# On-chip copy feeding the float32r side of the in-kernel transpose comparison, in the down-projection tail

A Trainium2 kernel in Tile, reviewed for correctness before it was run.

## The reference

~~~python
import jax, jax.numpy as jnp
from jax import lax
import numpy as np
D_MODEL = 1024
BATCH = 1
SEQ = 1024
DEPTH = 1
MIX_WIDTH = D_MODEL
ATT_WIDTH = MIX_WIDTH // 2
GMLP_WIDTH = MIX_WIDTH - ATT_WIDTH
ATT_HEAD_DIM = 64
N_ATT_HEADS = ATT_WIDTH // ATT_HEAD_DIM
N_GMLP_GROUPS = 8
GMLP_GROUP_DIM = GMLP_WIDTH // N_GMLP_GROUPS
CHUNK = 128
Q_BLOCK = 128
D_FF = 2816
CONV_WIDTH = 3
EPS = 1e-6
Q_END = ATT_WIDTH
K_END = 2 * ATT_WIDTH
V_END = 3 * ATT_WIDTH
U_END = V_END + GMLP_WIDTH
G_END = U_END + GMLP_WIDTH
IN_COLS = G_END + N_ATT_HEADS
kernel_name = "fox_gmlp_convffn_hybrid"
def rmsnorm(x, gain):
    xf = x.astype(jnp.float32)
    y = xf * lax.rsqrt(jnp.mean(xf * xf, axis=-1, keepdims=True) + EPS)
    return y.astype(x.dtype) * gain
def forgetting_attention(q, k, v, log_f):
    B, S, H, Dh = q.shape
    nb = S // Q_BLOCK
    c = jnp.cumsum(log_f, axis=1)
    c_k = c.transpose(0, 2, 1)[:, :, None, :]
    key_pos = jnp.arange(S)
    qb = q.reshape(B, nb, Q_BLOCK, H, Dh).transpose(1, 0, 2, 3, 4)
    cb = c.reshape(B, nb, Q_BLOCK, H).transpose(1, 0, 3, 2)
    pb = key_pos.reshape(nb, Q_BLOCK)
    scale = Dh ** -0.5
    def block(args):
        qi, ci, pi = args
        logits = jnp.einsum('bqhd,bkhd->bhqk', qi, k).astype(jnp.float32) * scale
        logits = logits + ci[..., None] - c_k
        causal = pi[:, None] >= key_pos[None, :]
        logits = jnp.where(causal, logits, -jnp.inf)
        p = jax.nn.softmax(logits, axis=-1).astype(v.dtype)
        return jnp.einsum('bhqk,bkhd->bqhd', p, v)
    out = lax.map(block, (qb, cb, pb))
    return out.transpose(1, 0, 2, 3, 4).reshape(B, S, H * Dh)
def chunked_spatial_gating(u, vg, v_gain, w_s, b_s):
    B, S, G, Dg = u.shape
    nc = S // CHUNK
    vg = rmsnorm(vg, v_gain.reshape(G, Dg))
    vc = vg.reshape(B, nc, CHUNK, G, Dg)
    w = w_s * jnp.tril(jnp.ones((CHUNK, CHUNK), dtype=w_s.dtype))
    mixed = jnp.einsum('gij,bnjgd->bnigd', w, vc) + b_s.T[None, None, :, :, None]
    return (u * mixed.reshape(B, S, G, Dg)).reshape(B, S, G * Dg)
def conv_ffn(x, w_up, conv_w, conv_b, w_down):
    h = x @ w_up
    h = lax.conv_general_dilated(
        h, conv_w[:, None, :], window_strides=(1,),
        padding=[(CONV_WIDTH - 1, 0)],
        dimension_numbers=('NWC', 'WIO', 'NWC'),
        feature_group_count=h.shape[-1]) + conv_b
    a, g = jnp.split(h, 2, axis=-1)
    return (jax.nn.silu(g) * a) @ w_down
def setup_inputs(seed: int = 0) -> dict:
    key = jax.random.key(seed)
    ks = jax.random.split(key, 16)
    f32 = jnp.float32
    x = jax.random.normal(ks[0], (BATCH, SEQ, D_MODEL), f32)
    norm_mix_g = 1.0 + 0.02 * jax.random.normal(ks[1], (DEPTH, D_MODEL), f32)
    w_in = jax.random.normal(ks[2], (DEPTH, D_MODEL, IN_COLS), f32) * D_MODEL ** -0.5
    b_forget = 2.0 + 0.5 * jax.random.normal(ks[3], (DEPTH, N_ATT_HEADS), f32)
    gmlp_norm_g = 1.0 + 0.02 * jax.random.normal(ks[4], (DEPTH, GMLP_WIDTH), f32)
    w_spatial = jax.random.normal(ks[5], (DEPTH, N_GMLP_GROUPS, CHUNK, CHUNK), f32) * CHUNK ** -0.5
    b_spatial = 1.0 + 0.1 * jax.random.normal(ks[6], (DEPTH, N_GMLP_GROUPS, CHUNK), f32)
    w_out = jax.random.normal(ks[7], (DEPTH, MIX_WIDTH, D_MODEL), f32) * MIX_WIDTH ** -0.5
    norm_ffn_g = 1.0 + 0.02 * jax.random.normal(ks[8], (DEPTH, D_MODEL), f32)
    w_up = jax.random.normal(ks[9], (DEPTH, D_MODEL, 2 * D_FF), f32) * D_MODEL ** -0.5
    conv_w = jax.random.normal(ks[10], (DEPTH, CONV_WIDTH, 2 * D_FF), f32) * CONV_WIDTH ** -0.5
    conv_b = 0.01 * jax.random.normal(ks[11], (DEPTH, 2 * D_FF), f32)
    w_down = jax.random.normal(ks[12], (DEPTH, D_FF, D_MODEL), f32) * D_FF ** -0.5
    norm_final_g = 1.0 + 0.02 * jax.random.normal(ks[13], (D_MODEL,), f32)
    return {"x": x, "norm_mix_g": norm_mix_g, "w_in": w_in, "b_forget": b_forget,
            "gmlp_norm_g": gmlp_norm_g, "w_spatial": w_spatial, "b_spatial": b_spatial,
            "w_out": w_out, "norm_ffn_g": norm_ffn_g, "w_up": w_up, "conv_w": conv_w,
            "conv_b": conv_b, "w_down": w_down, "norm_final_g": norm_final_g}
def reference(x, norm_mix_g, w_in, b_forget, gmlp_norm_g, w_spatial, b_spatial,
              w_out, norm_ffn_g, w_up, conv_w, conv_b, w_down, norm_final_g):
    B, S, _ = x.shape
    h = x
    for layer in range(DEPTH):
        xn = rmsnorm(h, norm_mix_g[layer])
        proj = xn @ w_in[layer]
        q = proj[..., :Q_END].reshape(B, S, N_ATT_HEADS, ATT_HEAD_DIM)
        k = proj[..., Q_END:K_END].reshape(B, S, N_ATT_HEADS, ATT_HEAD_DIM)
        v = proj[..., K_END:V_END].reshape(B, S, N_ATT_HEADS, ATT_HEAD_DIM)
        log_f = jax.nn.log_sigmoid(
            (proj[..., G_END:] + b_forget[layer]).astype(jnp.float32))
        att = forgetting_attention(q, k, v, log_f)
        uv = jax.nn.gelu(proj[..., V_END:G_END])
        u = uv[..., :GMLP_WIDTH].reshape(B, S, N_GMLP_GROUPS, GMLP_GROUP_DIM)
        vg = uv[..., GMLP_WIDTH:].reshape(B, S, N_GMLP_GROUPS, GMLP_GROUP_DIM)
        sg = chunked_spatial_gating(u, vg, gmlp_norm_g[layer], w_spatial[layer], b_spatial[layer])
        mix = jnp.concatenate([att, sg], axis=-1)
        h = h + mix @ w_out[layer]
        h = h + conv_ffn(rmsnorm(h, norm_ffn_g[layer]), w_up[layer], conv_w[layer],
                         conv_b[layer], w_down[layer])
    return rmsnorm(h, norm_final_g)
_drawn_inputs = setup_inputs
def setup_inputs(seed=0):
    import zlib
    import numpy as np
    out = dict(_drawn_inputs(seed))
    spreads = {}
    factors = {'norm_mix_g': 3.543,
     'gmlp_norm_g': 8.0,
     'norm_ffn_g': 4.552,
     'conv_b': 22.153,
     'norm_final_g': 7.537}
    for name, (base, spread) in spreads.items():
        noise = np.random.default_rng([zlib.crc32(name.encode()), seed]).standard_normal(out[name].shape)
        drawn = base * np.exp(spread * noise) if base else spread * noise
        out[name] = __import__('jax').numpy.asarray(drawn.astype(out[name].dtype))
    for name, factor in factors.items():
        out[name] = (out[name] * factor).astype(out[name].dtype)
    return out
~~~

## The kernel before

This version passed the check below.

Parts that the change does not touch are left out, as marked.

~~~python
from contextlib import ExitStack
import concourse.bass as bass
import concourse.tile as tile
from concourse import mybir
from concourse.masks import make_identity
from concourse._compat import with_exitstack
F32 = mybir.dt.float32
F32R = mybir.dt.float32r
BF16 = mybir.dt.bfloat16
AF = mybir.ActivationFunctionType
ALU = mybir.AluOpType
AX = mybir.AxisListType
P = 128
EPS = 1e-6
BIG = 3.0e38
MASK = -1.0e30
NFF = 22
WARM = 8
FILLS = {(-1, j): 1 for j in (6, 4, 2)} | {(h, s): 1 for h in range(6) for s in ((0, 2, 4) if h == 0 else (2, 4))}
FCFG = ("b", 4, 4)
UPPER = (4, 5, 6, 7, 8, 13, 14, 15)
C_G1, C_BS, C_CW = 0, 8, 16
C_CB = C_CW + 44 * 3
C_N = C_CB + 44
class Line:
    def __init__(self, eng, tc):
        self.eng, self.tc, self.on, self.last = eng, tc, False, None
    def __getattr__(self, name):
        f = getattr(self.eng, name)
        if not self.on:
            if self.last is None:
                return f
            floor = self.last
            def behind(*args, **kw):
                r = f(*args, **kw)
                after(self.tc, r, floor)
                return r
            return behind
        def call(*args, **kw):
            r = f(*args, **kw)
            if self.last is not None:
                after(self.tc, r, self.last)
            self.last = r
            return r
        return call
def after(tc, later, earlier):
    tc.add_manual_dep(later.ins, earlier.ins.name, mybir.DependencyInfo(
        mybir.DependencyClass.NoSync, mybir.DependencyReason.DATA), reason="order")
def waits(tc, later, earlier):
    tc.add_manual_dep(later.ins, earlier.ins.name, mybir.DependencyInfo(
        mybir.DependencyClass.Sync, mybir.DependencyReason.DATA), reason="wait")
@with_exitstack
def block_kernel(ctx: ExitStack, tc: tile.TileContext, xT, xtok, wuv, wuh, wv0, wva, wvk, wvl, wqk, cpk, bfv,
                 ggain, g2r, gfr, wsp, woa, wos, wup, wdn, out):
    nc = tc.nc
    act, dve, pool, pe, sp = Line(nc.scalar, tc), Line(nc.vector, tc), Line(nc.gpsimd, tc), nc.tensor, nc.sync
    cst = ctx.enter_context(tc.tile_pool(name="cst", bufs=1))
    sml = ctx.enter_context(tc.tile_pool(name="sml", bufs=4))
    base = ctx.enter_context(tc.tile_pool(name="mid", bufs=1))
    early = tc.alloc_tile_pool(name="early", bufs=1)
    raws = tc.alloc_tile_pool(name="raws", bufs=1, side="right")
    late = tc.alloc_tile_pool(name="late", bufs=1, side="right")
    drm = ctx.enter_context(tc.tile_pool(name="drm", bufs=1, space=bass.MemoryType.DRAM))
    FILL = FILLS
    FTAG, FB, BB = FCFG
    psa = tc.alloc_tile_pool(name="psa", bufs=4, space=bass.MemoryType.PSUM)
    uid = [0]
    def nm(s):
        uid[0] += 1
        return f"{s}_{uid[0]}"
    BUFS = {"x1": 4, "x2": 2, "t3": 1, "t2": 1, "t01": 1, "V": 4, "H": 4, "wy": 2, "gg": 2,
            "pt": 3, "G": 4, "A": 2, "whl": 4, "raw": 4}
    LATE = ("A", "G", "whl", "pt")
    def sb(tag, shape, dt=F32):
        return (base if tag == "x1" else raws if tag == "raw" else late if tag in LATE else early).tile(shape, dt, tag=tag, bufs=BUFS[tag], name=nm(tag))
    def bank():
        return psa.tile([P, 512], F32, tag="b", bufs=BB, name=nm("pb"))
    def fbank():
        return psa.tile([P, 512], F32, tag=FTAG, bufs=FB, name=nm("pf"))
    def sbank():
        return psa.tile([P, 512], F32, tag="s", name=nm("ps"))
    def f32(ap):
        return ap.bitcast(F32)
    cp = cst.tile([P, C_N], F32, name="cp")
    g1 = cst.tile([P, 8], F32, name="g1")
    act.dma_start(out=g1, in_=cpk[:, C_G1:C_G1 + 8])
    bs = cp[:, C_BS:C_BS + 8]
    eps = cst.tile([P, 1], F32, name="eps")
    one = cst.tile([P, 1], F32, name="one")
    lim = cst.tile([P, 1], F32, name="lim")
    dve.memset(eps, EPS)
    warm = sb("gg", [P, 512], BF16)
    dve.memset(warm, 0.0)
    act.activation(lim, eps, AF.Copy)
    wps = sbank()
    for _ in range(WARM):
        pe.matmul(wps, warm[:, 0:P], warm, start=True, stop=True)
    dve.memset(one, 1.0)
    dve.memset(lim, BIG)
    ident = cst.tile([P, P], F32, name="ident")
    make_identity(nc, ident)
    maskb = cst.tile([P, P], BF16, name="maskb")
    pool.memset(maskb, 0.0)
    pool.affine_select(out=maskb, in_=maskb, pattern=[[-1, P]], compare_op=ALU.is_ge,
                       fill=MASK, base=0, channel_multiplier=1)
    pad = cst.tile([P, 17], F32, name="pad")
    dve.memset(pad, 0.0)
    zf = cst.tile([P, 8, 17], F32, name="zf")
    rstd1 = cst.tile([P, 8], F32, name="rstd1")
    ss1 = cst.tile([P, 8], F32, name="ss1")
    qd = drm.tile([8, 2, 64, 1024], F32, name="qd")
    kd = drm.tile([8, 2, 64, 1024], F32, name="kd")
    rbd = drm.tile([8, P], F32, name="rbd")
    ncr = drm.tile([9, 1024], F32, name="ncr")
    ncd = drm.tile([4, 9, 1024], F32, name="ncd")
    vd = drm.tile([P, 1024], F32, name="vd")
    vx = drm.tile([3, P, 1024], F32, name="vx")
    vu = drm.tile([2, P, 4, 256], F32, name="vu")
    hpd = drm.tile([8, P, 1024], F32, name="hpd")
    h2d = drm.tile([8, P, 1024], F32, name="h2d")
    hx = drm.tile([NFF // 2, 8, P, 512], F32, name="hx")
    rsd = drm.tile([8, 8, P], F32, name="rsd")
    def split_w(src, hl, hi_eng="act", lo_eng="dve"):
        h, l = hl
        if hi_eng == "act":
            cast[:] = [act.copy(h, src)]
        elif hi_eng == "pool":
            pool.tensor_copy(h, src)
        else:
            dve.tensor_copy(h, src)
        eng = dve if lo_eng == "dve" else pool
        return eng.tensor_tensor(out=l, in0=src, in1=f32(h), op=ALU.subtract)
    gates, cast = {}, []
# ... lines 134 to 145 left out
    RAW = {n: [sb(t, [P, 2, 512]) for t in tags] for n, tags in (
        ("x21", ("V", "V")), ("x11", ("H", "H")), ("x22", ("x1", "x2")), ("x12", ("t3", "t2")))}
    XS = {n: xset(tags) for n, tags in (("B11", ("V", "V")), ("T2", ("H", "H")), ("B21", ("x1", "x2")))}
# ... lines 149 to 159 left out
    RTAG = ("wy", "wy", "whl", "whl", "whl", "whl")
    rn = [0]
    def ring(dt=F32R, n=512):
        rn[0] += 1
        return sb(RTAG[(rn[0] - 1) % 6], [P, 2, n], dt)
    def psq(tag):
        return psa.tile([P, 512], F32, tag="s" if tag in "ab" else "b", bufs=4, name=nm("q" + tag))
# ... lines 167 to 205 left out
    def tsplit(src, gate=None, n=512, tag=None):
# ... lines 207 to 211 left out
        return w
    def tmul(banks, w, n, k, first, apart=False, ms_=range(4), own=True):
        ops = [(m, c) for m in ms_ for c in range(3)]
        for m, c in sorted(ops, key=lambda o: (o[0] // 2, o[1])) if apart else ops:
            ms = slice(m * P, (m + 1) * P)
            xi, wi = ((0, 0), (0, 1), (1, 0))[c]
            pe.matmul(banks[m], xs(n, xi, k)[:, ms], w[:, wi, :], start=(first and k == 0 and c == 0 and (own or m % 2 == 0)),
                      stop=(k == 3 and c == 2), skip_group_check=True)
    def tprod(banks, src, n, first):
        for k in range(4):
            tmul(banks, tsplit(src(k)), n, k, first)
    def gelu(t, tt):
        act.activation(t, t, AF.Gelu_apprx_tanh, scale=rstd1[:, tt:tt + 1])
    B = [bank() for _ in range(4)]
    S = [sbank() for _ in range(4)]
# ... lines 227 to 242 left out
    for j in range(2):
        dve.tensor_tensor(out=tmp[j][0], in0=RAW["x11"][j], in1=RAW["x12"][j], op=ALU.subtract)
    def half(banks):
        return [b[:, 0:264] for b in banks]
    def low_w(i, k):
        return tsplit(wl[:, k, i, :] if k < 3 else wl3[i], n=264)
    def copies(banks, dst, gate=None):
        t = ring(F32).rearrange("p a c -> p (a c)")
        for m in range(4):
            act.copy(t[:, m * 256:m * 256 + 256], banks[m][:, 0:256])
            if gate is not None:
                act.copy(zf[:, 4 * gate + m, 0:8], banks[m][:, 256:264])
        sp.dma_start(out=dst, in_=t)
    def t2_of(j):
# ... lines 257 to 304 left out
    B, S = S, B
# ... lines 306 to 342 left out
    gms = cst.tile([P, 64], F32, name="gms")
# ... lines 344 to 406 left out
    S = [bank() for _ in range(4)]
# ... lines 408 to 422 left out
    for k in (1, 2, 3):
        low(w4[k], o1[k])
    pe.transpose(S[0][0:8, 384:512], rstd1, ident)
    S2 = [sbank() for _ in range(4)]
    for k in range(4):
        tmul(half(S2), w4[k], "B22", k, True)
    def product(ps, w, n, first):
        c = 0
        for k in range(4):
            ks = slice(k * P, (k + 1) * P)
            for wi, xi in ((0, 0), (0, 1), (1, 0)):
                pe.matmul(ps, w[:, wi, ks], xs(n, xi, k), start=(first and c == 0), stop=(c == 11),
                          skip_group_check=True)
                c += 1
    class Weights:
# ... lines 438 to 443 left out
        def split(self, *names):
            for n in names:
                self.w[n] = tsplit(self.src[n])
        def sums(self, eng=pool, part=3):
            a11, a21, a22 = self.a[:, 0, :], self.b[:, 0, :], self.b[:, 1, :]
            if part & 2:
# ... lines 450 to 453 left out
            if part & 1:
                eng.tensor_tensor(out=a21, in0=a21, in1=a22, op=ALU.add)
                self.src["S1"] = a21
        def last_sum(self, eng=pool):
            a12 = self.a[:, 1, :]
            eng.tensor_tensor(out=a12, in0=self.src["S2"], in1=a12, op=ALU.add)
            self.src["S4"] = a12
    W = [Weights(0)]
# ... lines 462 to 486 left out
    def forget():
# ... lines 488 to 493 left out
        act.copy(ones, one128)
        dve.scalar_tensor_tensor(out=tri, in0=maskb, scalar=0.0, in1=ident, op0=ALU.is_lt, op1=ALU.add)
        return c, r
    def forget_sums(c, r):
# ... lines 498 to 514 left out
        for o, m in ((64, tri), (128, ones)):
            pe.matmul(ps[:, o:o + 64], m, lh, start=True, stop=False)
            pe.matmul(ps[:, o:o + 64], m, ll, start=False, stop=True)
        whole, run = v3(ps[:, 128:192]), v3(e)
        dve.memset(run[:, :, 0:1], 0.0)
# ... lines 520 to 524 left out
        yield
        pe.transpose(ps[0:72, 192:320], c[:, 136:208], ident)
        rows = c[0:72, 272:400]
        act.activation(rows, ps[0:72, 192:320], AF.Copy, scale=-1.0)
# ... lines 529 to 671 left out
    def sg_split(wr, hi="act"):
        w = sb("whl", [P, 2, 512], F32R)
        split_w(wr, (w[:, 0], w[:, 1]), hi, "pool")
        return w
    def spatial_weights():
        wr = sb("pt", [P, 8, P])
        sp.dma_start(out=wr, in_=wsp)
        pool.affine_select(out=wr, in_=wr, pattern=[[0, 8], [1, P]], compare_op=ALU.is_ge,
                           fill=0.0, base=0, channel_multiplier=-1)
        return wr
    def spatial():
        tmp = [sb("pt", [P, 4, 256]), sb("t2", [P, 4, 256])]
        for g in range(8):
            ps = sbank() if g == 6 else bank()
            for hf in range(2):
                m = pe.matmul(ps[:, hf * 256:hf * 256 + 256], ws[:, g, :], vgt[hf][:, :, g * 64:(g + 1) * 64],
                              start=(hf == 0), stop=(hf == 1), skip_group_check=True)
            v3 = lambda t: t.rearrange("p (t d) -> p t d", d=64)
# ... lines 690 to 693 left out
            def second():
                act.activation(t, ps[:, 256:512], AF.Identity, bias=bs[:, g:g + 1])
                pool.tensor_tensor(out=u[1], in0=v3(t), in1=u[1], op=ALU.mult)
            if g < 7:
                second()
# ... lines 699 to 704 left out
    def turn_sg(hf, c, ps):
        if hf == 0:
            sgT[c] = sb("G", [P, 2, 1024], F32R)
        for t in range(4):
            seq(pe.transpose(ps[:, t * P:(t + 1) * P], ut[hf][:, t, c * P:(c + 1) * P], ident))
        return ps
    def sg_o(hf):
# ... lines 712 to 717 left out
    msk = idr[:, 0:512].bitcast(BF16)
    pool.memset(msk[:, 0:1024 - P], 0.0)
    pool.tensor_copy(msk[:, 1024 - P:1024], maskb)
    sums = [idr[0:72, c:c + P] for c in (512, 640, 896)]
    sp.dma_start(out=sums[0], in_=ncr.rearrange("h (t p) -> (h t) p", p=P))
    pool.tensor_copy(sums[1].bitcast(F32R), sums[0])
    pool.tensor_tensor(out=sums[2].bitcast(F32R), in0=sums[0], in1=sums[1], op=ALU.subtract)
    def vmul(banks, w, n):
        for j in range(2):
            for m in range(4):
                ms = slice(m * P, (m + 1) * P)
                o = m % 2 * 256
                for kk in range(2):
                    for c, (xi, wi) in enumerate(((0, 0), (0, 1), (1, 0))):
                        seq(pe.matmul(banks[m // 2][:, o:o + 256], xs(n, xi, 2 * j + kk)[:, ms],
                                      w[j][:, wi, kk * 256:kk * 256 + 256],
                                      start=(j == 0 and kk == 0 and c == 0 and m % 2 == 0),
                                      stop=(j == 1 and kk == 1 and c == 2), skip_group_check=True))
    loads, rows = [None] * 8, [None] * 8
    Q, R = ([sbank() for _ in range(2)] for _ in range(2))
# ... lines 738 to 741 left out
    for t in (a2s, b2s):
        pool.memset(f32(t[64:P]), 0.0)
    def head_loads(h):
        ab = [sb("x1", [P, 1024], F32R) for _ in range(2)]
# ... lines 746 to 756 left out
        rows[h] = sml.tile([P, 8], F32, tag="rs", name=nm("rs"))
# ... lines 758 to 768 left out
    Q = [sbank() for _ in range(2)]
# ... lines 770 to 777 left out
    for k in range(2):
        whs.append(sg_split(wrs[k], "pool"))
    for m in range(4):
        evac_v(m, 0, vk[:, m, :])()
# ... lines 782 to 802 left out
    TTAG = [("gg", "gg"), ("wy", "wy"), ("t2", "H"), ("t3", "H")]
    exs = []
    def row_tail(h):
        p, hh, rs = h // 2, h % 2, rows[h]
        ptr = bank()
        rt = idr[0:8, 640 + P * hh:640 + P * (hh + 1)]
        seq(pe.transpose(ptr[0:8, 0:P], rs, ident))
        act.copy(rt, ptr[0:8, 0:P])
        act.dma_start(out=rsd[h], in_=rt)
        sp.dma_start(out=attF[p][hh * 64:hh * 64 + 64, 1, :],
                     in_=rsd[h].rearrange("a b -> (a b)").unsqueeze(0).to_broadcast((64, 1024)))
    def pair_half(p, o):
# ... lines 815 to 817 left out
        if p < 3:
            pool.tensor_tensor(out=f[:, 0, o], in0=f[:, 0, o], in1=f[:, 1, o], op=ALU.mult)
            pool.tensor_copy(t[:, 0, o], f[:, 0, o])
            pool.tensor_tensor(out=t[:, 1, o], in0=f[:, 0, o], in1=f32(t[:, 0, o]), op=ALU.subtract)
        else:
            m = dve.tensor_tensor(out=f[:, 0, o], in0=f[:, 0, o], in1=f[:, 1, o], op=ALU.mult)
# ... lines 824 to 828 left out
    psa = tc.alloc_tile_pool(name="psb", bufs=4, space=bass.MemoryType.PSUM, side="right", reuse_waits="tile")
    psl = tc.alloc_tile_pool(name="psl", bufs=2, space=bass.MemoryType.PSUM, reuse_waits="tile")
    def place():
        return psl.tile([P, 1024], F32, tag="L", bufs=2, name=nm("pl"))
    def lbank():
        return psl.tile([P, 512], F32, tag="l", bufs=4, name=nm("pk"))
# ... lines 835 to 839 left out
    def logits_mm(h, j, ps):
# ... lines 841 to 844 left out
        for i, c in enumerate(range(0, n, w)):
            e = min(n, c + w)
            o = slice(i * 512, i * 512 + e - c)
            seq(pe.matmul(ps[:, o], A[:, qs], B[:, c:e], start=True, stop=False))
            seq(pe.matmul(ps[:, o], A2[:, qs], B2[:, c:e], start=False, stop=True))
        return ps
    def logits_min(h, j, ps):
# ... lines 852 to 857 left out
        mn = sml.tile([P, 1], F32, tag="mn", name=nm("mn"))
# ... lines 859 to 877 left out
    GROUPS = [((1, k),) for k in range(5)] + [((1, 5), (1, 7)), ((1, 6), (0, 2)), ((0, 0),), ((0, 1), (0, 3))]
# ... lines 879 to 886 left out
    def turn_p(g):
        ptr = bank()
        pt = sb("pt", [P, 2, 512], F32R)
        for half, k, j0, c, w in spans(g):
            for j in range(j0, 4 * half + 4):
                o = c + (j - j0) * P
                seq(pe.transpose(ptr[:, o:o + P], places[g[0], j // 2][j % 2][:, k * P:(k + 1) * P], ident))
        casts.append(act.copy(pt[:, 0, :], ptr))
        los.append(dve.tensor_tensor(out=pt[:, 1, :], in0=ptr, in1=f32(pt[:, 0, :]), op=ALU.subtract))
        return pt
    po = [None, None]
    def values(g, pt):
        h, x = g[0], None
        for half, k, j, c, w in spans(g):
# ... lines 901 to 904 left out
            for s in range(2):
                lhs = V[k // 2][:, k % 2, h, :, :].rearrange("p s d -> p (s d)")
                seq(pe.matmul(po[half][:, o:o + w], lhs, pt[:, s, c:c + w], start=(new and s == 0),
                              stop=(s == 1 and (half, k) in ((1, 6), (0, 3))), skip_group_check=True))
            if (half, k) in ((1, 6), (0, 3)):
# ... lines 910 to 917 left out
    def sg_out(whs):
        for hf in range(2):
            o = slice(hf * 512, hf * 512 + 512)
            for tt in range(8):
# ... lines 922 to 927 left out
                for k in range(4):
                    w = whs[k]
                    seq(pe.matmul(ps, sgT[k][:, 0, ts_], w[:, 0, :], start=(k == 0), stop=False))
                    seq(pe.matmul(ps, sgT[k][:, 0, ts_], w[:, 1, :], start=False, stop=False))
                    seq(pe.matmul(ps, sgT[k][:, 1, ts_], w[:, 0, :], start=False, stop=(k == 3)))
                def evac(ps=ps, hs=hs, tt=tt, o=o):
                    dve.tensor_tensor(out=hs, in0=ps, in1=hs, op=ALU.add)
# ... lines 935 to 943 left out
    EVAC, SPLIT = [], []
    filler = sg_out(whs)
    wo = []
    def wo_load(ks):
        for k in ks:
# ... lines 949 to 955 left out
            for hf in range(2):
                src = wr[:, hf * 512:hf * 512 + 512]
                pool.tensor_copy(w[hf][:, 0], src)
                pool.tensor_tensor(out=w[hf][:, 1], in0=src, in1=f32(w[hf][:, 0]), op=ALU.subtract)
            wo.append(w)
    def wmm(tt, hf, ps, ks_):
        ts_ = slice(tt * P, (tt + 1) * P)
        for k in ks_:
            w = wo[k][hf]
            for n, (a, b) in enumerate(((0, 0), (0, 1), (1, 0))):
                seq(pe.matmul(ps, attT[k][:, a, ts_], w[:, b, :], start=(k == 0 and n == 0), stop=(k == 3 and n == 2)))
    banks8 = {}
    EARLY = {36: (1,), 37: (2,)}
    STEPS = [[(h, g) for g in GROUPS[n:n + 2]] for h in range(8) for n in range(0, 9, 2)]
    NEXT = (((7,), (6,)), ((5,), (4,)), ((3,), (2,)), ((1,), (0,)), ((),))
# ... lines 971 to 1001 left out
    for n, step in enumerate(STEPS):
# ... lines 1003 to 1015 left out
        if n == 35:
            psl.release()
            psl = tc.alloc_tile_pool(name="psc", bufs=4, space=bass.MemoryType.PSUM, reuse_waits="tile")
# ... lines 1019 to 1062 left out
        for _ in range(min(len(SPLIT), 1 if n == 9 else 2)):
# ... lines 1064 to 1066 left out
            after(tc, act.copy(wt[:, 0], wr), out_copy or casts[-1])
            pool.tensor_tensor(out=wt[:, 1], in0=wr, in1=f32(wt[:, 0]), op=ALU.subtract)
        if n == 2:
            vh = sb("A", [P, 2, 4, 256])
# ... lines 1071 to 1076 left out
    def ut_(pool_, tag, shape, dt, bufs):
        return pool_.tile(shape, dt, tag=tag, bufs=bufs, name=nm(tag))
    AHEAD = 2
# ... lines 1080 to 1099 left out
    WA = [upw_a(i) for i in range(AHEAD)]
    W = [WA[0][1](("A11", "A12"))]
# ... lines 1102 to 1106 left out
    ss2 = cst.tile([P, 8], F32, name="ss2")
    early.release()
    upl = tc.alloc_tile_pool(name="upl", bufs=1, reuse_waits="tile")
    xtp = tc.alloc_tile_pool(name="xtp", bufs=1, reuse_waits="tile")
    g2b = xtp.tile([P, 1024], F32, name="g2b")
    sp.dma_start(out=g2b, in_=g2r.to_broadcast((P, 1024)))
    XB = {}
    def xb_tile(pool_, n):
        XB[n] = pool_.tile([P, 2, 4, 512], F32R, tag="x" + n, bufs=1, name="x" + n)
    for n in ("B11", "B21", "T2", "T3"):
        xb_tile(upl, n)
    xt = {n: xtp.tile([P, 4, 512], F32, tag="xt" + n, name="xt" + n) for n in ("B11", "B21", "B22")}
    def upw_b(i, out, inplace=False):
# ... lines 1120 to 1123 left out
        if inplace:
            s = [a21, ut_(upl, "sg", [P, 512], F32, 4), a11, a12]
            x = pool.tensor_tensor(out=a11, in0=a21, in1=a11, op=ALU.add)
            if i == 0:
                waits(tc, x, gates["own"])
            pool.tensor_tensor(out=s[1], in0=a11, in1=a22, op=ALU.add)
            pool.tensor_tensor(out=a21, in0=a21, in1=a22, op=ALU.add)
        else:
            s = [ut_(upl, "sg", [P, 512], F32, 4) for _ in range(4)]
            pool.tensor_tensor(out=s[0], in0=a21, in1=a22, op=ALU.add)
            pool.tensor_tensor(out=s[1], in0=s[0], in1=a11, op=ALU.add)
            pool.tensor_tensor(out=s[2], in0=a21, in1=a11, op=ALU.add)
        pool.tensor_tensor(out=s[3], in0=s[1], in1=a12, op=ALU.add)
        src = {"A22": a22, "S1": s[0], "S2": s[1], "S3": s[2], "S4": s[3]}
        def split(names):
# ... lines 1139 to 1168 left out
    def flip(tt):
        c = slice((tt % 4) * P, (tt % 4) * P + P)
        pp = []
        for kh in range(2):
            ps = bank()
            for j in range(4):
                k = 4 * kh + j
                t = pe.transpose(ps[:, j * P:(j + 1) * P], xn[tt][:, k * P:(k + 1) * P], ident)
                if tt < 7:
                    seq(t)
# ... lines 1179 to 1201 left out
    WB = [upw_b(0, W[0], True), upw_b(1, W[1], True)]
    FLIP = {(1, 1): 0, (5, 0): 4, (2, 0): 1, (3, 0): 5, (6, 0): 2, (7, 0): 3, (7, 1): 6}
# ... lines 1204 to 1214 left out
    upr = tc.alloc_tile_pool(name="upr", bufs=1, side="right", reuse_waits="tile")
    for n in ("T1", "T4", "B22"):
        xb_tile(upr, n)
    def product(ps, w, xb, first, last):
        n = 0
        for k in range(4):
            ks = slice(k * P, (k + 1) * P)
            for wi, xi in ((0, 0), (0, 1), (1, 0)):
                pe.matmul(ps, w[:, wi, ks], xb[:, xi, k, :], start=(first and n == 0), stop=(n == 11),
                          skip_group_check=True)
                n += 1
# ... lines 1226 to 1246 left out
    HID = [None] * NFF
# ... lines 1248 to 1263 left out
    LATE = 2
# ... lines 1265 to 1370 left out
    pst_ = [tc.alloc_tile_pool(name="pst", bufs=1, reuse_waits="tile")]
# ... lines 1372 to 1391 left out
        wa(("A11",))
        wb(("S2",))
        yield waited(i + 1) if i + 1 < AHEAD else up_a(i + 1, w)
        wa(("A12",))
        wb(("S3",))
        yield None
        wb(("S1", "A22", "S4"))
        yield None
    fin = None
    for i in range(NFF):
        if i == 2:
            gates.pop("sums")
        st, fin = up_b(i, W[i], st, i < AHEAD, nxt_of(i), fin)
    fin()
    pend.pop()(None)
    pst_[0].release()
    dn = tc.alloc_tile_pool(name="dn", bufs=1, reuse_waits="tile")
    NP = NFF // 2
    gfb = dn.tile([P, 1024], F32, name="gfb")
    ssf = dn.tile([P, 8, 2], F32, name="ssf")
    ssa = dn.tile([P, 1], F32, name="ssa")
    banks = [lbank() if j < 4 else bank() for j in range(8)]
    RING = {"xr": (upl, "sg", 4), "xh": (base, "x1", 4), "wh": (upr, "whb", 6)}
    def dt_(tag, shape, dt):
        p_, t, n = RING[tag]
        return ut_(p_, t, shape, dt, n)
    wd, big = [], []
    for p_, n in ((upl, "B11"), (upl, "T2"), (upl, "B21"), (upl, "T3"), (upr, "T1"), (upr, "T4"), (upr, "B22")):
        t = ut_(p_, "x" + n, [P, 2, 4, 512], F32, 1)
        for j in range(2):
            (wd if len(wd) < NP else big).append(t[:, j])
    y = [None] * 8
    XI = {"A11": 0, "A12": 1, "A22": 2, "S1": 3, "S2": 4, "S3": 5, "S4": 6}
    def wload(p_, b):
        sp.dma_start(out=wd[p_][:, b, :], in_=wdn[(2 * p_ + b // 2) * P:(2 * p_ + b // 2 + 1) * P, (b % 2) * 512:(b % 2) * 512 + 512])
    def dprod(xn_, wsrc, bk, first, wb=None, tail=1, cut=None, taken=None):
        def prep(p_):
            xr = dt_("xr", [P, 512], F32)
            sp.dma_start(out=xr, in_=hx[p_, XI[xn_]])
            if wb is not None:
                wload(p_, wb)
            xh = dt_("xh", [P, 2, 512], F32R)
            split_w(xr, (xh[:, 0], xh[:, 1]))
            src = wsrc(p_)
            wh = dt_("wh", [P, 2, 512], F32R)
            split_w(src, (wh[:, 0], wh[:, 1]))
            return xh, wh
        def step(m, p_, xh, wh, ps=None, o=slice(0, 512)):
            ms = slice(m * P, (m + 1) * P)
            new = ps is not None and p_ == NP - tail
            for n, (xi, wi) in enumerate(((0, 0), (0, 1), (1, 0))):
                pe.matmul((banks[bk + m] if ps is None else ps)[:, o], xh[:, xi, ms], wh[:, wi, o],
                          start=((first and p_ == 0 or new) and n == 0),
                          stop=(p_ == NP - 1 and n == 2), skip_group_check=True)
        for p_ in range(NP - tail):
            xh, wh = prep(p_)
            for m in range(4):
                step(m, p_, xh, wh)
        if cut:
            taken()
        rest = [(p_, *prep(p_)) for p_ in range(NP - tail, NP)]
        for m in range(4):
            if cut and m == 3:
                for ps, o in ((banks[m], slice(0, cut)), (banks[bk + m], slice(cut, 512))):
                    for r in rest:
                        step(m, *r, ps, o)
                continue
            for r in rest:
                step(m, *r)
    def blk(b):
        return lambda p_: wd[p_][:, b, :]
    def t1(p_):
        d = wd[p_]
        dve.tensor_tensor(out=d[:, 0, :], in0=d[:, 0, :], in1=d[:, 1, :], op=ALU.subtract)
        return d[:, 0, :]
    def t2(p_):
        d = wd[p_]
        dve.tensor_tensor(out=d[:, 0, :], in0=d[:, 3, :], in1=d[:, 0, :], op=ALU.add)
        return d[:, 0, :]
    def t3(p_):
        d = wd[p_]
        dve.tensor_tensor(out=d[:, 1, :], in0=d[:, 3, :], in1=d[:, 1, :], op=ALU.subtract)
        return d[:, 1, :]
    def t4(p_):
        d = wd[p_]
        dve.tensor_tensor(out=d[:, 2, :], in0=d[:, 0, :], in1=d[:, 2, :], op=ALU.subtract)
        return d[:, 2, :]
    lo, hi = slice(0, 512), slice(512, 1024)
    dprod("A11", blk(0), 0, True, 0)
    x1, x3, u2 = ([t[:, m, :] for m in range(4)] for t in big)
    for m in range(4):
        act.copy(x1[m], banks[m])
    dprod("S4", blk(3), 4, True, 3)
    sp.dma_start(out=gfb, in_=gfr.to_broadcast((P, 1024)))
    for tt in range(8):
        y[tt] = dn.tile([P, 1024], F32, name="y%d" % tt)
        sp.dma_start(out=y[tt], in_=h2d[tt])
    for m in range(4):
        act.copy(x3[m], banks[4 + m])
    dprod("A12", blk(2), 0, False, 2)
    for m in range(4):
        dve.tensor_tensor(out=y[m][:, lo], in0=banks[m], in1=y[m][:, lo], op=ALU.add)
        act.activation(u2[m], y[m][:, lo], AF.Square, accum_out=ssf[:, m, 0:1])
    for p_ in range(NP):
        wload(p_, 1)
    dprod("S1", t1, 4, False)
    for m in range(4):
        dve.tensor_tensor(out=x3[m], in0=x3[m], in1=banks[4 + m], op=ALU.subtract)
        dve.tensor_tensor(out=y[m][:, hi], in0=banks[4 + m], in1=y[m][:, hi], op=ALU.add)
        dve.tensor_tensor(out=y[4 + m][:, hi], in0=y[4 + m][:, hi], in1=x3[m], op=ALU.add)
    probe0 = dn.tile([P, 512], F32, name="probe0")
    probe = dn.tile([P, 512], F32, name="probe")
    identr = dn.tile([P, P], F32R, name="identr")
    seen = dn.tile([P, 512], F32, name="seen")
    dve.tensor_copy(probe0, y[0][:, lo])
    sp.dma_start(out=probe, in_=probe0)
    act.copy(identr, ident)
    for j in range(4):
        o = slice(j * P, (j + 1) * P)
        pe.transpose(banks[0][:, o], probe[:, o], ident)
    for j in range(4):
        o = slice(j * P, (j + 1) * P)
        pe.transpose(banks[1][:, o].bitcast(F32R), probe[:, o].bitcast(F32R), identr)
    act.copy(seen, banks[0])
    dve.tensor_tensor(out=seen, in0=seen, in1=banks[1], op=ALU.subtract)
    dve.scalar_tensor_tensor(out=y[0][:, lo], in0=seen, scalar=1.0e30, in1=y[0][:, lo], op0=ALU.mult, op1=ALU.add)
    dprod("S2", t2, 0, True)
    def finish(tt, done, root=True):
        j = 0 if done is lo else 1
        b, r = ssf[:, tt, j:j + 1], ssf[:, tt, 1 - j:2 - j]
        if root:
            act.activation(r, r, AF.Sqrt, bias=b, scale=1.0 / 1024)
            dve.reciprocal(r, r)
        todo = lo if done is hi else hi
        act.activation(y[tt][:, done], y[tt][:, done], AF.Copy, scale=r)
        dve.scalar_tensor_tensor(out=y[tt][:, todo], in0=y[tt][:, todo], scalar=r, in1=gfb[:, todo],
                                 op0=ALU.mult, op1=ALU.mult)
        rows_ = out[tt * P:(tt + 1) * P, :]
        for o in (todo, done) if tt == 6 else (slice(0, 1024),):
            sp.dma_start(out=rows_[:, o], in_=y[tt][:, o])
    def gain(tt, half):
        dve.tensor_tensor(out=y[tt][:, half], in0=y[tt][:, half], in1=gfb[:, half], op=ALU.mult)
        b = ssf[:, tt, 0 if half is lo else 1:1 if half is lo else 2]
        dve.tensor_scalar(out=b, in0=b, scalar1=1.0 / 1024, scalar2=EPS, op0=ALU.mult, op1=ALU.add)
    for m in range(4):
        dve.tensor_tensor(out=u2[m], in0=banks[m], in1=x1[m], op=ALU.subtract)
        dve.tensor_tensor(out=y[m][:, hi], in0=y[m][:, hi], in1=u2[m], op=ALU.subtract)
        act.activation(x1[m], y[m][:, hi], AF.Square, accum_out=ssf[:, m, 1:2])
        gain(m, lo)
        finish(m, lo)
        dve.tensor_tensor(out=y[4 + m][:, lo], in0=y[4 + m][:, lo], in1=u2[m], op=ALU.add)
    dprod("S3", t3, 4, True)
    for m in range(4):
        dve.tensor_tensor(out=u2[m], in0=u2[m], in1=banks[4 + m], op=ALU.subtract)
        dve.tensor_tensor(out=y[4 + m][:, hi], in0=y[4 + m][:, hi], in1=u2[m], op=ALU.add)
        act.activation(x3[m], y[4 + m][:, hi], AF.Square, accum_out=ssf[:, 4 + m, 1:2])
        gain(4 + m, hi)
    CUT = 256
    def less(m, ps, o):
        return dve.tensor_tensor(out=y[4 + m][:, o], in0=y[4 + m][:, o], in1=ps[:, o], op=ALU.subtract)
    def taken():
        less(3, banks[7], lo)
    dprod("A22", t4, 4, False, tail=4, cut=CUT, taken=taken)
    act.on = dve.on = True
    a, b = slice(0, CUT), slice(CUT, 512)
    for m in range(4):
        r, b_ = (ssf[:, 4 + m, j:j + 1] for j in range(2))
        if m < 3:
            less(m, banks[4 + m], lo)
            act.activation(x3[m], y[4 + m][:, lo], AF.Square, accum_out=r)
            if m == 2:
                act.activation(r, r, AF.Sqrt, bias=b_, scale=1.0 / 1024)
                less(3, banks[3], a)
                act.activation(x3[3][:, a], y[7][:, a], AF.Square, accum_out=ssa)
                dve.reciprocal(r, r)
                b7 = ssf[:, 7, 1:2]
            finish(4 + m, hi, m < 2)
            if m == 2:
                dve.scalar_tensor_tensor(out=b7, in0=ssa, scalar=1.0 / 1024, in1=b7, op0=ALU.mult, op1=ALU.add)
        else:
            less(3, banks[7], b)
            act.activation(x3[3][:, b], y[7][:, b], AF.Square, accum_out=r)
            finish(7, hi)
    dn.release()
    upl.release()
    upr.release()
    raws.release()
    psl.release()
    psa.release()
def layouts(inp):
    import numpy as np
    g = {n: np.asarray(a) for n, a in inp.items()}
    x = g["x"][0]
    w_in = g["w_in"][0]
    kh = w_in.reshape(2, 4, P, 2568)
    uv = np.stack([kh[:, :, :, 1536:2048], kh[:, :, :, 2048:2560]])
    uv = uv.transpose(2, 3, 0, 1, 4).reshape(4, P, 4, 512)
    uh, uv = uv[:, :, 2:4], uv[:, :, 0:2].transpose(2, 0, 1, 3)
    xt = x.T.reshape(8, P, 2, 512).transpose(2, 0, 1, 3)
    wv0 = np.concatenate([kh[:, :, :, 1024:1280], kh[:, :, :, 2560:2568]], axis=3).transpose(1, 2, 0, 3)
    vk = kh[:, :, :, 1024:1536].reshape(2, 4, P, 2, 256)
    gk_ = kh[:, :, :, 2560:2568]
    own_ = np.concatenate([vk[:, :, :, 0], gk_], axis=3).transpose(0, 2, 1, 3).reshape(2, P, 1056)
    oth = vk[:, 0:3, :, 1].transpose(0, 2, 1, 3).reshape(2, P, 768)
    wva = np.concatenate([own_, oth], axis=2)
    wvk = np.concatenate([vk[0, 3, :, 1], vk[1, 3, :, 1]], axis=1)
    wvl = np.stack([vk[i, :, :, j].transpose(1, 0, 2).reshape(P, 1024) for i, j in ((0, 1), (1, 1), (0, 0))])
    qk = w_in[:, :1024].reshape(2, 4, P, 2, 4, P).transpose(4, 2, 3, 0, 1, 5)[:, :, ::-1].reshape(4, P, 4, 512)
    cw = g["conv_w"][0].reshape(3, 44, P).transpose(2, 1, 0).reshape(P, 132)
    cb = g["conv_b"][0].reshape(44, P).T
    col = lambda v: v.reshape(8, P).T
    cpk = np.concatenate([col(g["norm_mix_g"][0]), g["b_spatial"][0].T, cw, cb], axis=1)
    w_out = g["w_out"][0]
    woa = w_out[:512].reshape(4, P, 1024)
    wos = w_out[512:].reshape(2, 2, P, 2, 512).transpose(3, 0, 2, 1, 4)
    wu = g["w_up"][0].reshape(2, 4, P, 2, NFF, P).transpose(4, 2, 3, 0, 1, 5)[:, :, ::-1].reshape(NFF, P, 4, 512)
    r = {"xT": xt, "xtok": x, "wuv": uv, "wuh": uh, "wv0": wv0, "wva": wva, "wvk": wvk, "wvl": wvl, "wqk": qk, "cpk": cpk,
         "bfv": g["b_forget"][0].reshape(1, 8), "ggain": g["gmlp_norm_g"][0].reshape(1, 512),
         "g2r": g["norm_ffn_g"][0].reshape(1, 1024), "gfr": g["norm_final_g"].reshape(1, 1024),
         "wsp": g["w_spatial"][0].transpose(2, 0, 1), "woa": woa, "wos": wos, "wup": wu, "wdn": g["w_down"][0]}
    return {n: np.ascontiguousarray(a) for n, a in r.items()}
def kernel(**inputs):
    import numpy as np
    import concourse.bacc as bacc
    from concourse.bass_utils import run_bass_kernel_spmd
    arrays = layouts(inputs)
    nc = bacc.Bacc("TRN2", target_bir_lowering=False, num_devices=1, dynamic_dma_scratch_size=1024)
    args = {n: nc.dram_tensor(n, a.shape, mybir.dt.from_np(a.dtype), kind="ExternalInput").ap()
            for n, a in arrays.items()}
    args["out"] = nc.dram_tensor("out", (1024, 1024), F32, kind="ExternalOutput").ap()
    with tile.TileContext(nc) as tc:
        block_kernel(tc, **args)
    r = run_bass_kernel_spmd(nc, [arrays], core_ids=[0])
    return np.ascontiguousarray(r.results[0]["out"])[None]
~~~

## The change

The tail of the kernel compares two 128×128-block transposes of the same 512 columns of `y[0]`, one in float32 and one through a float32r view. It adds their difference, scaled by 1.0e30, back into `y[0]`, so any disagreement becomes visible and exact agreement leaves the output unchanged. This version stages the float32r operand with a GpSimd copy whose two sides are both viewed as float32r, in place of a DMA. The float32 transpose now reads the original tile `probe0` directly.

~~~diff
--- before.py
+++ after.py
@@ -6,8 +6,9 @@
 from concourse._compat import with_exitstack
 F32 = mybir.dt.float32
 F32R = mybir.dt.float32r
 BF16 = mybir.dt.bfloat16
+U32 = mybir.dt.uint32
 AF = mybir.ActivationFunctionType
 ALU = mybir.AluOpType
 AX = mybir.AxisListType
 P = 128
@@ -1503,13 +1504,13 @@
     probe = dn.tile([P, 512], F32, name="probe")
     identr = dn.tile([P, P], F32R, name="identr")
     seen = dn.tile([P, 512], F32, name="seen")
     dve.tensor_copy(probe0, y[0][:, lo])
-    sp.dma_start(out=probe, in_=probe0)
+    pool.tensor_copy(probe.bitcast(F32R), probe0.bitcast(F32R))
     act.copy(identr, ident)
     for j in range(4):
         o = slice(j * P, (j + 1) * P)
-        pe.transpose(banks[0][:, o], probe[:, o], ident)
+        pe.transpose(banks[0][:, o], probe0[:, o], ident)
     for j in range(4):
         o = slice(j * P, (j + 1) * P)
         pe.transpose(banks[1][:, o].bitcast(F32R), probe[:, o].bitcast(F32R), identr)
     act.copy(seen, banks[0])
~~~

## The check

The check is the build for the chip, then a run in the instruction-level simulator with its race detector on. The run must end, and the outputs must be finite and agree with the reference within bounds. The ways it can end:

A. it passes
B. a data race: two accesses to the same memory (SBUF, PSUM or DRAM) that nothing orders, a PSUM bank conflict among them
C. a semaphore race: a wait that different increments can meet, or an increment or clear that is not ordered with a wait and can change what the wait sees
D. deadlock or hang: instructions wait on each other for ever, whether the build finds the cycle, the simulator stops, or the run times out
E. NaN or inf turns up in an output or on the way
F. wrong values: finite, but they differ from the reference by more than the check allows
G. a read of memory that was never written or still holds another tile's data, or an access out of bounds
H. the build refuses the kernel: no space, an operand or instruction that the hardware rules do not allow, or a check of the builder such as low-precision accumulation
I. the chip stops the program with an error

## The review, before the run

**Numerics of the new copy (least trusted).** The comparison is a bit-exactness test:
- `seen = banks[0] - banks[1]`
- `y[0][:, lo] += 1.0e30 * seen`

The earlier version passed with unrounded float32 bits. `dve.tensor_copy(probe0, y[0][:, lo])` keeps the full float32 value, the DMA moved bytes between two F32 tiles, and both transposes read that same `probe`. So the float32r transpose itself moves bits without loss.

Now the sides differ. `banks[0]` comes from `probe0`. `banks[1]` comes from `probe`, which is written by `pool.tensor_copy(probe.bitcast(F32R), probe0.bitcast(F32R))`.

The rest of the kernel depends on an engine write to a float32r output being a rounding write. In `wo_load`, `pool.tensor_copy(w[hf][:, 0], src)` is followed by `in0=src, in1=f32(w[hf][:, 0]), op=ALU.subtract`. `sums[1]` and `sums[2]` follow the same pattern on the same engine. The low part exists only because that write drops mantissa bits.

The open question is whether a float32r view on the input turns the copy into a byte move. A bitcast changes the label and does not round `probe0`. For DMAs, the Trainium skill's page "DMA: Bandwidth & Descriptors" says a float32r source is read as float32, so a float32r destination always casts. By the same rule, this GpSimd copy reads full float32 and rounds on the way out.

If it rounds, nearly every element differs. With |y| around 1 to 30 and a relative rounding near 2^-12, the difference is about 1e-4 to 1e-2. Scaled, that adds about 1e26 to 1e28 to `y[0][:, lo]`.

**Finite or infinite.** The square sum `ssf[:, 0, 0:1]` of `y[0][:, lo]` was taken before the probe, so nothing squares the large values. Afterwards `gain(0, lo)` multiplies by `gfb` (about 7.5) and `finish(0, lo)` scales by `r`. The result stays below about 1e30, well under 3.4e38. The damage would be finite and confined to rows 0–127, columns 0–511 of `out`. `y[4 + m][:, lo]` takes `u2`, not `y[0][:, lo]`.

**Ordering.**
- `probe0`: DVE writes it; GpSimd and TensorE read it. Tile orders both reads after the write.
- `probe`: GpSimd writes it; TensorE reads it through a bitcast of the same tile, so the dependency is tracked. The DMA is gone, and no semaphore is written by hand.
- `pool` has neither `on` nor `last` set in the code shown, so the `Line` wrapper should add no edge. `act.on = dve.on = True` comes later.

**PSUM.**
- `banks[0]` and `banks[1]` were read into `y` after the `A12` product. The transposes wait for those reads.
- ScalarE reads `banks[0]` and DVE reads `banks[1]`, which are different banks. The subtraction has one PSUM input.
- `dprod("S2", t2, 0, True)` starts new groups after those reads. This part is unchanged.

**Uninitialised reads and bounds.** The copy fills all 128×512 of `probe`, and the four 128-column slices cover exactly that. `identr` is filled by `act.copy`.

**Space.** No tile is added and no shape changes. `U32` is defined and unused.

**Build rules.** GpSimd touches only SBUF here. GpSimd copies into float32r outputs already build. `.bitcast` on a whole tile is probably fine, since `ring(F32).rearrange(...)` calls a view method on a tile. The shown code elsewhere reads float32r tiles on elementwise engines through `f32(...)`, so a float32r input to a copy has little precedent and a refusal is possible. The operand rules of the float32r transpose are no harder than before, because its producer now has a float32r output.

**Remaining doubt.** If the simulator treats a copy with equal dtypes as a byte move, the difference is zero and the check passes. No line of the kernel supports that.

A 0.18, B 0.01, C 0.01, D 0.01, E 0.03, F 0.64, G 0.01, H 0.10, I 0.01

Forecast: F.

## The result

The version gave wrong values.

~~~text
output 0 (1, 1024, 1024): relative error 2.727e+25 (under 2e-2 is asked for); farthest at (0, 0, 159): -1.0080894760562868e+28 for -3.4558982849121094
~~~

## Why

The fault is in two changed lines acting together:

- `pool.tensor_copy(probe.bitcast(F32R), probe0.bitcast(F32R))`
- `pe.transpose(banks[0][:, o], probe0[:, o], ident)`

The copy does not keep the bits. It writes a float32r output, and low mantissa bits of `probe0` are lost on the way into `probe`. The second line makes the float32 transpose read the unrounded original, while the float32r transpose still reads `probe`. The subtraction into `seen` therefore yields the rounding error instead of zero. `scalar=1.0e30` magnifies that error, and the result is added to `y[0][:, lo]`.

**Arithmetic.** After the probe, `gain(0, lo)` multiplies by `gfb` and `finish(0, lo)` multiplies by `r`. The reported value is -1.008e28, so `seen * gfb * r` is about -1.008e-2 there. The final gain is drawn around 7.537, so `seen` is about 1.3e-3 of row 0's root mean square.

`seen` is in transposed order. Column 159 is block 1, offset 31, so `seen[0, 159]` comes from `y[0][31, 128]`. The printed -3.456 is thus not the number that was rounded. The row holding the worst element stores the error of another row.

For a source element of three to five times the root mean square, the relative error is about 2.7e-4 to 4.5e-4, between 2^-12 and 2^-11. That fits a dropped mantissa tail.

It does not fit an ordering fault. Stale or unrelated finite data in `probe` would make `seen` about as large as `y` and the output near 1e30 or 1e31. Unwritten memory would have read as NaN.

**What the earlier version settles.** There a DMA between two F32 tiles filled `probe`, both transposes read it, and the check passed. Any nonzero difference would have been multiplied by 1.0e30, so the two transposes gave equal results on those unrounded bits. Apart from the first one's source tile the transposes are unchanged, so the new difference lies between `probe` and `probe0`.

**Repair.** No repair was run. The smallest one is to restore `sp.dma_start(out=probe, in_=probe0)` and leave the rest (not run in this combination). Source and destination are both F32, so nothing is cast. Both transposes would then see the same bits, so `seen` should be zero and `y[0]` should keep its value. This addresses the cause.

Another way is to put `probe` back into the first transpose and keep the copy (not run). Both sides would then read the same rounded bits, and `y[0]` should stay intact. The rounding would still happen and merely go unmeasured.

Deleting the probe block should also restore the output, since the result needs none of it (not run).

`U32 = mybir.dt.uint32` has nothing to do with the failure, because nothing in the diff uses it.

**Not settled.** The number of bits kept, and whether they are rounded or truncated, is open. So is whether a copy through F32 or U32 views on GpSimd would be exact: neither was run.

## On a chip

If GpSimd on the chip also drops mantissa bits when it writes float32r, the harm is the same, because the subtraction and the factor 1.0e30 are real instructions. That it does so rests on the kernel's own high/low splits, such as `wo_load`, and on the simulator's result. The Trainium skill's page "DMA: Bandwidth & Descriptors" says of DMAs that a float32r destination always casts; that is no statement about a GpSimd copy, so the chip's behaviour in this copy is not shown.

## The review in hindsight

The review named the cause and the letter. Two steps decided it. From the earlier pass it concluded that "the float32r transpose itself moves bits without loss". From `wo_load` it saw that "The low part exists only because that write drops mantissa bits". With "A bitcast changes the label and does not round `probe0`", a nonzero difference was the likely outcome. Its size estimate, about 1e26 to 1e28, is for the amount added to `y[0][:, lo]`, before `gfb` and `r`; the reported 1.008e28, after them, is of the order of its upper end. Its finiteness argument separated F from E, and the reported position lies in the region it named.

There are two real weaknesses. "By the same rule, this GpSimd copy reads full float32" stretches a rule about DMAs to an engine. The `wo_load` pattern has a plain float32 source, so the float32r-to-float32r case was inferred rather than shown. The review kept 0.18 on A for that gap.

The range "|y| around 1 to 30" was also assumed without support. Taking `seen` in units of the row's root mean square, as `seen * r` does, gives the output's size without it.

The review did not note that `seen` is in transposed order. That would matter to anyone comparing the printed element with its own reference value, but it did not affect the forecast.

## What to carry to other kernels

When a byte-moving DMA is replaced by an engine copy, check the output dtype of the copy. Bitcasting both sides to float32r did not make it a byte move here. Where code compares two paths bit for bit, check that both start from the same stored bits, especially when a change gives one side a different source tile. The size of an error helps diagnosis: after undoing the scale factors, a residue of a few 1e-4 of the source value, as estimated here, points to lost mantissa bits, while stale data would usually differ by about the size of the values themselves.
